# Spreading the cached-key loads of the sample attention over several weight steps, with a new VectorE cost for transposes

A Trainium2 kernel in Tile, reviewed for correctness before it was run.

## The reference

~~~python
import math
import jax, jax.numpy as jnp
from jax import lax
import numpy as np
D_MODEL = 2048
BATCH = 1
SEQ = 256
DEPTH = 1
DEC_BATCH = 8
DEC_SEQ = 8
PAST_LEN = 2048
PAGE_SIZE = 128
D_A = D_MODEL // 2
CHUNK = 128
SGU_GROUPS = 8
SGU_HEAD = D_A // SGU_GROUPS
D_B = D_MODEL // 2
CONV_WIDTH = 31
N_MEM = 256
N_MEM_HEADS = 4
D_C = D_MODEL // 2
MEM_HEAD_DIM = D_C // N_MEM_HEADS
N_BRANCH = 3
D_FF = 4 * D_MODEL
N_IN = 2 * D_A + 2 * D_B + D_C + N_BRANCH * D_MODEL
SPLITS = [D_A, 2 * D_A, 2 * D_A + D_B, 2 * D_A + 2 * D_B, 2 * D_A + 2 * D_B + D_C]
EPS = 1e-6
kernel_name = "gated_parallel_sgu_conformer_memattn_decoder_step"
def rms_norm(x, g):
    xf = x.astype(jnp.float32)
    y = xf * lax.rsqrt(jnp.mean(xf * xf, axis=-1, keepdims=True) + EPS)
    return (y * g.astype(jnp.float32)).astype(x.dtype)
def layer_norm(x, g, b):
    xf = x.astype(jnp.float32)
    mu = jnp.mean(xf, axis=-1, keepdims=True)
    xc = xf - mu
    y = xc * lax.rsqrt(jnp.mean(xc * xc, axis=-1, keepdims=True) + EPS)
    return (y * g.astype(jnp.float32) + b.astype(jnp.float32)).astype(x.dtype)
def mem_kv(mem, mem_norm_g, w_mem_kv):
    b = mem.shape[0]
    kv = rms_norm(mem, mem_norm_g) @ w_mem_kv
    k, v = jnp.split(kv, 2, axis=-1)
    return (k.reshape(b, N_MEM, N_MEM_HEADS, MEM_HEAD_DIM),
            v.reshape(b, N_MEM, N_MEM_HEADS, MEM_HEAD_DIM))
def causal_dwconv(c_ext, conv_w, conv_b):
    out = lax.conv_general_dilated(
        c_ext, conv_w[:, None, :].astype(c_ext.dtype), window_strides=(1,), padding='VALID',
        dimension_numbers=('NWC', 'WIO', 'NWC'), feature_group_count=D_B)
    return out + conv_b
def layer(x, mem_k, mem_v, conv_hist,
          attn_norm_g, w_in, b_gate, sgu_ln_g, sgu_ln_b, sgu_w, sgu_b, w_a_out,
          conv_w, conv_b, conv_ln_g, conv_ln_b, w_b_out, w_c_out, w_o,
          mlp_norm_g, w_up, w_down):
    bsz, s, _ = x.shape
    h = rms_norm(x, attn_norm_g)
    z = h @ w_in
    u, v, glu_a, glu_b, q, gates = jnp.split(z, SPLITS, axis=-1)
    u = jax.nn.gelu(u)
    v = layer_norm(jax.nn.gelu(v), sgu_ln_g, sgu_ln_b)
    n = min(s, CHUNK)
    vc = v.reshape(bsz, s // n, n, SGU_GROUPS, SGU_HEAD)
    w_s = sgu_w[:, :n, :n] * jnp.tril(jnp.ones((n, n), dtype=sgu_w.dtype))
    mixed = jnp.einsum('gts,bcsgh->bctgh', w_s, vc) + sgu_b[:, :n].T[None, None, :, :, None]
    y_a = (u * mixed.reshape(bsz, s, D_A)) @ w_a_out
    c = glu_a * jax.nn.sigmoid(glu_b)
    c_ext = jnp.concatenate([conv_hist.astype(c.dtype), c], axis=1)
    dc = causal_dwconv(c_ext, conv_w, conv_b)
    y_b = jax.nn.silu(layer_norm(dc, conv_ln_g, conv_ln_b)) @ w_b_out
    new_hist = c_ext[:, -(CONV_WIDTH - 1):]
    qh = q.reshape(bsz, s, N_MEM_HEADS, MEM_HEAD_DIM)
    scores = jnp.einsum('bshd,bmhd->bhsm', qh, mem_k).astype(jnp.float32) / math.sqrt(MEM_HEAD_DIM)
    probs = jax.nn.softmax(scores, axis=-1).astype(mem_v.dtype)
    o = jnp.einsum('bhsm,bmhd->bshd', probs, mem_v).reshape(bsz, s, D_C)
    y_c = o @ w_c_out
    g = jax.nn.sigmoid(gates + b_gate).reshape(bsz, s, N_BRANCH, D_MODEL)
    merged = g[:, :, 0] * y_a + g[:, :, 1] * y_b + g[:, :, 2] * y_c
    x = x + merged @ w_o
    h2 = rms_norm(x, mlp_norm_g)
    x = x + jnp.square(jax.nn.relu(h2 @ w_up)) @ w_down
    return x, new_hist, v
def setup_inputs(seed: int = 0) -> dict:
    key = jax.random.key(seed)
    ks = jax.random.split(key, 32)
    f32 = jnp.float32
    def nrm(k, shape, scale):
        return jax.random.normal(k, shape, f32) * scale
    return {
        "x_prompt": nrm(ks[0], (BATCH, SEQ, D_MODEL), 1.0),
        "x_sample": nrm(ks[1], (DEC_BATCH, DEC_SEQ, D_MODEL), 1.0),
        "mem_prompt": nrm(ks[2], (BATCH, N_MEM, D_MODEL), 1.0),
        "cache_mem_k": nrm(ks[3], (DEPTH, DEC_BATCH, N_MEM, N_MEM_HEADS, MEM_HEAD_DIM), 1.0),
        "cache_mem_v": nrm(ks[4], (DEPTH, DEC_BATCH, N_MEM, N_MEM_HEADS, MEM_HEAD_DIM), 1.0),
        "state_conv": nrm(ks[5], (DEPTH, DEC_BATCH, CONV_WIDTH - 1, D_B), 0.5),
        "attn_norm_g": 1.0 + nrm(ks[6], (DEPTH, D_MODEL), 0.02),
        "w_in": nrm(ks[7], (DEPTH, D_MODEL, N_IN), D_MODEL ** -0.5),
        "b_gate": nrm(ks[8], (DEPTH, N_BRANCH * D_MODEL), 0.02),
        "sgu_ln_g": 1.0 + nrm(ks[9], (DEPTH, D_A), 0.02),
        "sgu_ln_b": nrm(ks[10], (DEPTH, D_A), 0.02),
        "sgu_w": nrm(ks[11], (DEPTH, SGU_GROUPS, CHUNK, CHUNK), CHUNK ** -0.5),
        "sgu_b": 1.0 + nrm(ks[12], (DEPTH, SGU_GROUPS, CHUNK), 0.1),
        "w_a_out": nrm(ks[13], (DEPTH, D_A, D_MODEL), D_A ** -0.5),
        "conv_w": nrm(ks[14], (DEPTH, CONV_WIDTH, D_B), CONV_WIDTH ** -0.5),
        "conv_b": nrm(ks[15], (DEPTH, D_B), 0.02),
        "conv_ln_g": 1.0 + nrm(ks[16], (DEPTH, D_B), 0.02),
        "conv_ln_b": nrm(ks[17], (DEPTH, D_B), 0.02),
        "w_b_out": nrm(ks[18], (DEPTH, D_B, D_MODEL), D_B ** -0.5),
        "mem_norm_g": 1.0 + nrm(ks[19], (DEPTH, D_MODEL), 0.02),
        "w_mem_kv": nrm(ks[20], (DEPTH, D_MODEL, 2 * D_C), D_MODEL ** -0.5),
        "w_c_out": nrm(ks[21], (DEPTH, D_C, D_MODEL), D_C ** -0.5),
        "w_o": nrm(ks[22], (DEPTH, D_MODEL, D_MODEL), D_MODEL ** -0.5),
        "mlp_norm_g": 1.0 + nrm(ks[23], (DEPTH, D_MODEL), 0.02),
        "w_up": nrm(ks[24], (DEPTH, D_MODEL, D_FF), D_MODEL ** -0.5),
        "w_down": nrm(ks[25], (DEPTH, D_FF, D_MODEL), D_FF ** -0.5),
        "final_norm_g": 1.0 + nrm(ks[26], (D_MODEL,), 0.02),
    }
def reference(x_prompt, x_sample, mem_prompt, cache_mem_k, cache_mem_v, state_conv,
              attn_norm_g, w_in, b_gate, sgu_ln_g, sgu_ln_b, sgu_w, sgu_b, w_a_out,
              conv_w, conv_b, conv_ln_g, conv_ln_b, w_b_out, mem_norm_g, w_mem_kv,
              w_c_out, w_o, mlp_norm_g, w_up, w_down, final_norm_g):
    xp, xs = x_prompt, x_sample
    mk_p, mv_p, hist_p, hist_s, chunk_v_s = [], [], [], [], []
    for l in range(DEPTH):
        lw = (attn_norm_g[l], w_in[l], b_gate[l], sgu_ln_g[l], sgu_ln_b[l], sgu_w[l], sgu_b[l],
              w_a_out[l], conv_w[l], conv_b[l], conv_ln_g[l], conv_ln_b[l], w_b_out[l],
              w_c_out[l], w_o[l], mlp_norm_g[l], w_up[l], w_down[l])
        k_p, v_p = mem_kv(mem_prompt, mem_norm_g[l], w_mem_kv[l])
        zero_hist = jnp.zeros((xp.shape[0], CONV_WIDTH - 1, D_B), xp.dtype)
        xp, hp, _ = layer(xp, k_p, v_p, zero_hist, *lw)
        xs, hs, vs = layer(xs, cache_mem_k[l], cache_mem_v[l], state_conv[l], *lw)
        mk_p.append(k_p)
        mv_p.append(v_p)
        hist_p.append(hp)
        hist_s.append(hs)
        chunk_v_s.append(vs)
    y_prompt = rms_norm(xp, final_norm_g)
    y_sample = rms_norm(xs, final_norm_g)
    new_mem_k_prompt = jnp.stack(mk_p, axis=0)
    new_mem_v_prompt = jnp.stack(mv_p, axis=0)
    new_conv_state_prompt = jnp.stack(hist_p, axis=0)
    new_conv_state_sample = jnp.stack(hist_s, axis=0)
    new_chunk_v_sample = jnp.stack(chunk_v_s, axis=0)
    return (y_prompt, y_sample, new_mem_k_prompt, new_mem_v_prompt,
            new_conv_state_prompt, new_conv_state_sample, new_chunk_v_sample)
_first_inputs = setup_inputs
def setup_inputs(seed=0):
    import zlib
    import numpy as np
    out = dict(_first_inputs(seed))
    spreads = {}
    factors = {'b_gate': 8.0,
     'sgu_ln_g': 8.101,
     'sgu_ln_b': 8.314,
     'conv_b': 4.237,
     'conv_ln_g': 7.497,
     'conv_ln_b': 8.0,
     'mem_norm_g': 8.462,
     'mlp_norm_g': 3.375,
     'final_norm_g': 8.342,
     'cache_mem_k': 3.377,
     'cache_mem_v': 2.689,
     'sgu_b': 4.321}
    for name, (base, spread) in spreads.items():
        noise = np.random.default_rng([zlib.crc32(name.encode()), seed]).standard_normal(out[name].shape)
        drawn = base * np.exp(spread * noise) if base else spread * noise
        out[name] = __import__('jax').numpy.asarray(drawn.astype(out[name].dtype))
    for name, factor in factors.items():
        out[name] = (out[name] * factor).astype(out[name].dtype)
    return out
_narrow_inputs = setup_inputs
def setup_inputs(seed=0):
    out = dict(_narrow_inputs(seed))
    wider = {'sgu_ln_g': 3.2,
     'sgu_ln_b': 3.2,
     'conv_ln_g': 3.41,
     'conv_ln_b': 3.21,
     'final_norm_g': 3.25}
    for name, times in wider.items():
        mean = out[name].mean()
        out[name] = (mean + times * (out[name] - mean)).astype(out[name].dtype)
    return out
_drawn_inputs = setup_inputs
def setup_inputs(seed=0):
    import zlib
    import numpy as np
    out = dict(_drawn_inputs(seed))
    spreads = {}
    factors = {}
    for name, (base, spread) in spreads.items():
        noise = np.random.default_rng([zlib.crc32(name.encode()), seed]).standard_normal(out[name].shape)
        drawn = base * np.exp(spread * noise) if base else spread * noise
        out[name] = __import__('jax').numpy.asarray(drawn.astype(out[name].dtype))
    for name, factor in factors.items():
        out[name] = (out[name] * factor).astype(out[name].dtype)
    return out
~~~

## The kernel before

This version passed the check below.

Parts that the change does not touch are left out, as marked.

~~~python
from collections import defaultdict
from contextlib import ExitStack
import concourse.bass as bass
import concourse.tile as tile
from concourse import mybir
from concourse.masks import make_identity
from concourse._compat import with_exitstack
F32 = mybir.dt.float32
F32R = mybir.dt.float32r
AF = mybir.ActivationFunctionType
ALU = mybir.AluOpType
AX = mybir.AxisListType
D = 2048
NP, NS, NT = 256, 64, 320
DEPTH_LOAD = 4
RAW_BUFS = 3
DEPTH_SPLIT = 2
EPS = 1e-6
CONV_PACE = 0.75
WARM = 5
class PacedVector:
    HALF = ("tensor_scalar", "tensor_copy")
    def __init__(self, engine):
        self.engine = engine
        self.spent = 0.0
    def __getattr__(self, name):
        fn = getattr(self.engine, name)
        def call(*args, **kw):
            out = kw["out"] if "out" in kw else args[0]
            n = out.size() // out.partition_size()
            self.spent += 0.08 + n * (0.0006 if name in self.HALF else 0.00105)
            return fn(*args, **kw)
        return call
@with_exitstack
def decoder_step_kernel(
    ctx: ExitStack,
    tc: tile.TileContext,
    x_prompt, x_sample, mem_prompt, cache_k, cache_v, state_conv,
    attn_g, w_in, b_gate, sgu_ln_g, sgu_ln_b, sgu_w, sgu_b, w_a_out,
    conv_w, conv_b, conv_ln_g, conv_ln_b, w_b_out, mem_g, w_kv,
    w_c_out, w_o, mlp_g, w_up, w_down, final_g,
    y_prompt, y_sample, out_k, out_v, out_hist_p, out_hist_s, out_chunk_v,
):
    nc = tc.nc
    V = PacedVector(nc.vector)
    pool = ctx.enter_context(tc.tile_pool(name="sb", bufs=1))
    psum = ctx.enter_context(tc.tile_pool(name="ps", bufs=1, space=bass.MemoryType.PSUM))
    counter = [0]
    def sb(shape, tag, dt=F32, bufs=1, name=None):
        counter[0] += 1
        return pool.tile(shape, dt, tag=tag, name=f"{name or tag}_{counter[0]}", bufs=bufs)
    def ps_main(shape):
        counter[0] += 1
        return psum.tile(shape, F32, tag="main", name=f"acc_{counter[0]}", bufs=6)
    def ps_misc(shape):
        counter[0] += 1
        return psum.tile(shape, F32, tag="misc", name=f"misc_{counter[0]}", bufs=2)
    def tmp():
        return sb([128, NT], "tr", bufs=3)
    def f32(ap):
        return ap.bitcast(F32)
    def split(hi, lo, src):
        nc.scalar.activation(hi, src, AF.Copy)
        V.tensor_tensor(out=lo, in0=src, in1=f32(hi), op=ALU.subtract)
    def split_scaled(hi, lo, src, g):
        nc.scalar.activation(hi, src, AF.Copy, scale=g)
        V.scalar_tensor_tensor(
            out=lo, in0=src, scalar=g, in1=f32(hi), op0=ALU.mult, op1=ALU.subtract
        )
    delayed = []
    clock = [0]
    def after(n, fn):
        delayed.append((clock[0] + n, fn))
    def run_delayed():
        clock[0] += 1
        due = [d for d in delayed if d[0] <= clock[0]]
        for d in due:
            delayed.remove(d)
            d[1]()
    def newton(r, v, t):
        V.tensor_tensor(out=t, in0=r, in1=r, op=ALU.mult)
        V.tensor_tensor(out=t, in0=t, in1=v, op=ALU.mult)
        V.tensor_scalar(t, t, -0.5, 1.5, op0=ALU.mult, op1=ALU.add)
        V.tensor_tensor(out=r, in0=r, in1=t, op=ALU.mult)
    def flush():
        while delayed:
            delayed.pop(0)[1]()
    def rstd_chain(v, r, t, sums, scale, then=None, gap=1, between=()):
        V.tensor_scalar(v, sums, scale, EPS, op0=ALU.mult, op1=ALU.add)
        def root():
            nc.scalar.activation(r, v, AF.Sqrt)
        def invert():
            V.reciprocal(r, r)
        def refine():
            newton(r, v, t())
            if then:
                then()
        for k, fn in enumerate((root, invert, refine)):
            if gap:
                after((k + 1) * gap, fn)
            else:
                fn()
                for other in between[k:k + 1]:
                    other()
    def rstd_row(v, sums, scale):
        r = sb([128, NT], "rstd")
        rstd_chain(v, r, tmp, sums, scale)
        return r
    def rstd_col(sums, scale, n=1, then=None, gap=1, between=()):
        c = sb([128, 3, 4], "rs", bufs=2)
        v, t, r = c[:, 0, :n], c[:, 1, :n], c[:, 2, :n]
        rstd_chain(v, r, lambda: t, sums, scale, then, gap, between)
        return r
    groups = []
    def add_group(src, k0, nk, n0, kind, key):
        groups.append(dict(src=src, k0=k0, nk=nk, n0=n0, kind=kind, key=key))
    win = w_in[0]
    for n in range(2):
# ... lines 119 to 151 left out
    NH = len(halves)
# ... lines 153 to 155 left out
    def pieces(j):
        return (slice(0, 1), slice(1, 2)) if j == 0 else (slice(0, 2),)
    def load_to(i):
        while issued[0] <= min(i, NH - 1):
# ... lines 160 to 162 left out
            r0 = (g["k0"] + 2 * h) * 128
            src = g["src"][r0:r0 + 256, g["n0"]:g["n0"] + 512].rearrange("(k p) n -> p k n", p=128)
            for ks in pieces(j):
                nc.sync.dma_start(t[:, ks], src[:, ks])
            raws[j] = t
            issued[0] += 1
# ... lines 169 to 190 left out
    def split_to(i):
        while issued[1] <= min(i, NH - 1):
            j = issued[1]
            issued[1] += 1
            split_alloc(j)
            if halves[j][0]["src"] is win:
                for k in range(2):
                    split_part(j, k)
            else:
                nc.scalar.activation(parts[j][0], parts[j][1], AF.Copy)
    def residue_to(i):
        while issued[2] <= min(i, NH - 1):
            j = issued[2]
            issued[2] += 1
            residue_alloc(j)
            if halves[j][0]["src"] is win:
                for k in range(2):
                    residue_part(j, k)
            else:
                hi, t, lo = parts[j]
                V.tensor_tensor(out=lo, in0=t, in1=f32(hi), op=ALU.subtract)
    side = defaultdict(list)
    def spread(lo, hi, steps):
        slots = [i for i in range(lo, hi) if not ends[i]] or [lo]
        for s, fn in enumerate(steps):
            side[slots[s * len(slots) // len(steps)]].append(fn)
    def later(at, fn):
        side[at].append(fn)
    S = {}
    def prologue():
        rest = sb([104, 128], "tr", bufs=3, name="vrows")
        S["rest"] = rest
        ag = sb([16, 128], "tr", bufs=3, name="agrows")
        nc.sync.dma_start(ag, attn_g[0].rearrange("(r c) -> r c", c=128))
        xn = sb([128, 2, D], "T1", name="xn")
        xs = sb([64, D], "T2", name="xs")
        xp_v = x_prompt[0].rearrange("(t p) d -> p t d", p=128)
        xs_v = x_sample.rearrange("b s d -> (b s) d")
        def x_load(c0, w):
            cs = slice(c0, c0 + w)
            nc.sync.dma_start(xn[:, :, cs], xp_v[:, :, cs])
            nc.sync.dma_start(xs[:, cs], xs_v[:, cs])
        S["x_load"] = x_load
        for j, (c0, w) in enumerate(((0, 256), (256, 256), (512, 512))):
# ... lines 235 to 249 left out
        S["col"] = {"attn_g": 104}
        for name, src, n in (
            ("mlp_g", mlp_g, 16), ("mem_g", mem_g, 16), ("b_gate", b_gate, 48),
            ("conv_b", conv_b, 8), ("conv_ln_g", conv_ln_g, 8), ("conv_ln_b", conv_ln_b, 8),
        ):
            nc.gpsimd.dma_start(rest[r0:r0 + n, :], src[0].rearrange("(r c) -> r c", c=128))
            S["col"][name] = r0
            r0 += n
# ... lines 258 to 281 left out
    def early_steps():
# ... lines 283 to 293 left out
        def sq_step(c, i):
            a, p, c0 = S["toks"][i]
            d = sb([128, 512], "at", bufs=3)
            nc.scalar.activation(
                d[:p], a[:, 512 * c:512 * (c + 1)], AF.Square, accum_out=S["xss"][:p, i, c:c + 1]
# ... lines 299 to 303 left out
        def spread_step():
            for i, (a, p, c0) in enumerate(S["toks"]):
                b = ss[i] = sb([128, 128], "at", bufs=3)
                V.tensor_copy(b[:p], ss["r"][:p, i:i + 1].to_broadcast([p, 128]))
        def row_step():
# ... lines 309 to 320 left out
    def conv_setup():
# ... lines 322 to 327 left out
        for g in range(2):
            nc.sync.dma_start(
                hist[:, g], state_conv[0, 4 * g:4 * g + 4].rearrange("b t c -> (b t) c")
            )
        nc.sync.dma_start(cwn, conv_w[0])
        nc.sync.dma_start(out_hist_s[0, :, 0:14, :], state_conv[0, :, 8:22, :])
        for t in cx:
            nc.gpsimd.memset(t[:, :, 0:30], 0.0)
# ... lines 336 to 363 left out
    def conv_step(ct, w):
# ... lines 365 to 368 left out
        wc = S["cw"][:, ct, w:w + 1]
        for out, src in ((o, c[:, w:w + NP]), (os_, cs[:, :, w:w + 8])):
            if w == 0:
                V.tensor_scalar(out, src, wc, col("conv_b", ct), op0=ALU.mult, op1=ALU.add)
            else:
                V.scalar_tensor_tensor(
                    out=out, in0=src, scalar=wc, in1=out, op0=ALU.mult, op1=ALU.add
                )
    def conv_state_steps():
        ident = S["ident"]
        steps = []
        def prompt(g):
            p = ps_misc([128, 4, 128])
            for i in range(4):
                nc.tensor.transpose(p[:, i], cx_of(4 * g + i)[:, 158:286], ident)
            t = sb([128, 512], "at", bufs=3)
            nc.scalar.activation(t, p.rearrange("p a b -> p (a b)"), AF.Copy)
            nc.gpsimd.dma_start(out_hist_p[0, 0, :, 512 * g:512 * (g + 1)], t[98:128, :])
        def sample(g):
            p = ps_misc([128, 4, 128])
            d = sb([128, 4, 128], "at", bufs=3)
            for i in range(4):
                c = cx_of(4 * g + i)[:, 286:590].rearrange("p (b w) -> p b w", w=38)
# ... lines 392 to 394 left out
            for i in range(4):
                nc.tensor.transpose(p[:, i], d[:, i], ident)
            t = sb([128, 512], "at", bufs=3)
            nc.scalar.activation(t, p.rearrange("p a b -> p (a b)"), AF.Copy)
            for b in range(8):
# ... lines 400 to 406 left out
    def conv_ln_steps():
# ... lines 408 to 428 left out
        def sq_step(c0, c1):
            for c in range(c0, c1):
                if c == 0:
                    nc.scalar.activation(st["acc"], dc[:, 0], AF.Square)
                else:
                    t = tmp()
                    nc.scalar.activation(t, dc[:, c], AF.Square)
# ... lines 436 to 498 left out
    TOKW = (0, 128, 192)
# ... lines 500 to 506 left out
    def v_ln_steps():
# ... lines 508 to 516 left out
        def rstd():
            st["r"] = rstd_col(st["mv"][:, :, 1], 1.0, 3)
        def scale(tt, half):
            if tt == 0 and half == 0:
                flush()
            cs = slice(512 * half, 512 * (half + 1))
            v = vn[tt][:, cs]
            V.scalar_tensor_tensor(
# ... lines 525 to 530 left out
            )
            if tt == 2 and half == 1:
                nc.gpsimd.dma_start(
                    out_chunk_v[0].rearrange("b s c -> (b s) c"), vn[2][64:128, :]
# ... lines 535 to 539 left out
    def mix_step(g):
        vn, sgub, u = S["vnat"], S["sgub"], S["u"][:, g]
        p = ps_misc([128, 512])
        cs = slice(128 * g, 128 * (g + 1))
        for c in range(2):
            nc.tensor.matmul(
# ... lines 546 to 569 left out
    def mem_load(i):
# ... lines 571 to 573 left out
        t = sb([128, 2, 1024], ("T7", "T4a")[i], name="mem")
        nc.sync.dma_start(
            t, mem_prompt[0, :, 1024 * i:1024 * (i + 1)].rearrange("(t p) d -> p t d", p=128)
        )
        S["mem"][i] = t
    def mem_sq_step(i, t):
        for c in range(2):
            d = sb([128, 512], "at", bufs=3)
            src = S["mem"][i][:, t, 512 * c:512 * (c + 1)]
            acc = sb([128, 1], "ss", bufs=3)
            nc.scalar.activation(d, src, AF.Square, accum_out=acc)
            tot = S["mss"][:, 0, t:t + 1]
            if i == 0 and c == 0:
                V.tensor_copy(tot, acc)
            else:
                V.tensor_tensor(out=tot, in0=tot, in1=acc, op=ALU.add)
        if i == 1 and t == 1:
# ... lines 591 to 606 left out
        if n == 0 and t == 0:
            S["kT"] = sb([128, 8, 256], "T7", name="kT")
        p = ps_misc([128, 4, 128])
        heads = kn.rearrange("p (h i j) -> p h j i", h=2, j=2)
        for j in range(4):
            nc.tensor.transpose(p[:, j], heads[:, j // 2, j % 2], S["ident"])
        nc.scalar.activation(S["kT"][:, 4 * n:4 * n + 4, 128 * t:128 * (t + 1)], p, AF.Copy)
    def attn_prompt_steps(h):
        st = {}
        kt = (2 * h, 2 * h + 1)
        def scores():
            if h == 0:
                S["ob"] = sb([128, 2, 8, NT], "T2", F32R, name="ob")
            st["sc"] = ps_misc([128, 2, 256])
            for t in range(2):
                for j in range(2):
                    nc.tensor.matmul(
                        st["sc"][:, t], S["q"][:, kt[j], 128 * t:128 * (t + 1)],
                        S["kT"][:, kt[j]], start=(j == 0), stop=(j == 1),
                    )
            after(1, peak)
            after(2, soft)
            after(3, scale)
        def peak():
            mx = sb([128, 2], "mx", bufs=2)
            V.reduce_max(mx, st["sc"], axis=AX.X)
            st["nb"] = sb([128, 2], "nb", bufs=2)
            V.tensor_scalar(st["nb"], mx, -1.0 / 16, None, op0=ALU.mult)
        def soft():
            st["p"] = sb([128, 2, 256], "at", bufs=3)
            st["sm"] = sb([128, 2], "sm", bufs=2)
            for t in range(2):
                nc.scalar.activation(
                    st["p"][:, t], st["sc"][:, t], AF.Exp, bias=st["nb"][:, t:t + 1],
                    scale=1.0 / 16, accum_out=st["sm"][:, t:t + 1],
                )
        def scale():
            r = sb([128, 2], "rr", bufs=2)
            V.reciprocal(r, st["sm"])
            for t in range(2):
                V.tensor_scalar(st["p"][:, t], st["p"][:, t], r[:, t:t + 1], None, op0=ALU.mult)
        def tr():
            pp = ps_misc([128, 2, 256])
            for mt in range(2):
                for t in range(2):
                    nc.tensor.transpose(
                        pp[:, mt, 128 * t:128 * (t + 1)],
                        st["p"][:, t, 128 * mt:128 * (mt + 1)], S["ident"],
                    )
            st["pT"] = sb([128, 2, 256], "at", bufs=3)
            nc.scalar.activation(st["pT"], pp, AF.Copy)
        def pv():
            o = ps_misc([128, 2, 256])
            for j in range(2):
                for mt in range(2):
                    nc.tensor.matmul(
                        o[:, j], S["vn"][:, mt, 128 * kt[j]:128 * (kt[j] + 1)],
                        st["pT"][:, mt], start=(mt == 0), stop=(mt == 1),
                    )
            split(S["ob"][:, 0, 2 * h:2 * h + 2, 0:NP], S["ob"][:, 1, 2 * h:2 * h + 2, 0:NP], o)
        return [scores, tr, pv]
    cache_seq = []
    for g in range(2):
        cache_seq += [("k", 4 * g + b) for b in range(4)] + [("v", 4 * g + b) for b in range(4)]
    cache_tiles = {}
    cache_next = [0]
    def cache_load():
        j = cache_next[0]
        if j >= len(cache_seq):
            return
        cache_next[0] += 1
        kind, b = cache_seq[j]
        t = sb([128, 2, 1024], ("T7", "T4a")[j % 2], name="cache")
        cache_tiles[(kind, b)] = t
        if kind == "v":
            src = cache_v[0, b].rearrange("m h d -> m (h d)")
            nc.gpsimd.dma_start(t, src.rearrange("(t p) c -> p t c", p=128))
            return
        rows = t.rearrange("p t (m h e) -> p (t m h) e", m=4, h=4)
        src = cache_k[0, b].rearrange("(k m) h (q e) -> q k (m h) e", k=32, q=4)
        for q in range(4):
            nc.sync.dma_start(rows[32 * q:32 * (q + 1)], src[q])
    def attn_sample_steps(g):
        st = {}
        steps = []
        def tr_k(b, i):
            rows = cache_tiles[("k", b)].rearrange(
                "p t (m h i j) -> p h j (t m) i", m=4, h=4, j=2
            )
            if i == 0:
                st["kT"] = sb([128, 8, 256], "T4b", name="kTb")
            for kt in range(4 * i, 4 * i + 4):
                V.transpose(
                    st["kT"][:, kt].rearrange("p (k m) -> p m k", k=32), rows[:, kt // 2, kt % 2]
                )
            if i == 1:
                cache_tiles.pop(("k", b))
                cache_load()
        def scores(b):
            sc = ps_misc([128, 512])
            for j in range(2):
                for h in range(4):
                    nc.tensor.matmul(
                        sc[32 * h:32 * h + 32, 0:256],
                        S["q"][:, 2 * h + j, NP + 32 * g:NP + 32 * g + 32],
                        st["kT"][:, 2 * h + j], start=(j == 0), stop=(j == 1),
                    )
            nb = sb([128, 2], "nb", bufs=2)
            sm = sb([128, 2], "sm", bufs=2)
            p = st["p"] = tmp()
            def peak():
                mx = sb([128, 2], "mx", bufs=2)
                V.reduce_max(mx[:, 0:1], sc[:, 0:256], axis=AX.X)
                V.tensor_scalar(nb[:, 0:1], mx[:, 0:1], -1.0 / 16, None, op0=ALU.mult)
            def soft():
                nc.scalar.activation(
                    p[:, 0:256], sc[:, 0:256], AF.Exp, bias=nb[:, 0:1], scale=1.0 / 16,
                    accum_out=sm[:, 0:1],
                )
            def scale():
                r = sb([128, 2], "rr", bufs=2)
                V.reciprocal(r[:, 0:1], sm[:, 0:1])
                V.tensor_scalar(
                    p[:, 0:256], p[:, 0:256], r[:, 0:1], S["mask"][:, b % 4:b % 4 + 1],
                    op0=ALU.mult, op1=ALU.mult,
                )
            after(1, peak)
            after(2, soft)
            after(3, scale)
        def tr_p(b):
            b4 = b % 4
            pp = ps_misc([128, 2, 256])
            for mt in range(2):
                nc.tensor.transpose(
                    pp[:, 0, 128 * mt:128 * (mt + 1)], st["p"][:, 128 * mt:128 * (mt + 1)], S["ident"]
                )
            if b4 % 2 == 0:
                st[("pT", b4 // 2)] = sb([128, 2, 256], "at", bufs=3)
            nc.scalar.activation(st[("pT", b4 // 2)][:, b4 % 2], pp[:, 0], AF.Copy)
        def pv(b):
            b4 = b % 4
            v = cache_tiles[("v", b)]
            if b4 == 0:
                st["o"] = ps_misc([128, 512])
            for mt in range(2):
                for h in range(4):
                    nc.tensor.matmul(
                        st["o"][32 * h:32 * h + 32, 0:256],
                        st[("pT", b4 // 2)][:, b4 % 2, 128 * mt + 32 * h:128 * mt + 32 * h + 32],
                        v[:, mt, 256 * h:256 * (h + 1)],
                        start=(b4 == 0 and mt == 0), stop=(b4 == 3 and mt == 1),
                    )
            cache_tiles.pop(("v", b))
            cache_load()
            if b4 == 3:
                st["os"] = tmp()
                nc.scalar.activation(st["os"][:, 0:256], st["o"][:, 0:256], AF.Copy)
        def fin():
            pp = ps_misc([128, 2, 256])
            for j in range(2):
                nc.tensor.transpose(
                    pp[:, j, 0:128], st["os"][:, 128 * j:128 * (j + 1)], S["ident"]
                )
            ob = S["ob"]
            for j in range(2):
                src = pp[:, j, 0:128].rearrange("p (h c) -> p h c", h=4)
                hi = ob[:, 0].rearrange("p (h j) t -> p h j t", j=2)[:, :, j, NP + 32 * g:NP + 32 * g + 32]
                lo = ob[:, 1].rearrange("p (h j) t -> p h j t", j=2)[:, :, j, NP + 32 * g:NP + 32 * g + 32]
                split(hi, lo, src)
        def T(b):
            return [lambda i=i: tr_k(b, i) for i in range(2)]
# ... lines 778 to 807 left out
    def final_step(n, tt):
# ... lines 809 to 811 left out
        flat = p.rearrange("p a b -> p (a b)")
        cs = slice(512 * n, 512 * (n + 1))
        d = sb([128, 512], "at", bufs=3)
        nc.scalar.activation(d, flat, AF.Square, accum_out=S["fss"][:, tt, n:n + 1])
        V.tensor_tensor(out=yn_of(tt)[:, cs], in0=flat, in1=S["fg"][:, cs], op=ALU.mult)
    def final_tile(m):
        p = (ps_misc if m % 2 else ps_main)([128, 512])
        for tt in range(3):
            nc.tensor.transpose(
# ... lines 821 to 823 left out
    def final_sums(m, p):
        for tt in range(3):
            src = p[:, 128 * tt:128 * (tt + 1)]
            acc = S["fss"][:, tt, 3 + m - 12:4 + m - 12]
            d = sb([128, 512], "at", bufs=3)[:, :128]
            nc.scalar.activation(d, src, AF.Square, accum_out=acc)
    def final_gain(m, p, tts=(0, 1, 2)):
        cs = slice(128 * m, 128 * (m + 1))
        for tt in tts:
            V.tensor_tensor(
# ... lines 834 to 836 left out
    def final_out(tiles):
# ... lines 838 to 851 left out
        ):
            cs = slice(c0, c0 + w)
            y, rc = yn_of(tt)[:, cs], r[:, tt:tt + 1]
            if k % 3 == 1:
                nc.scalar.activation(y, y, AF.Copy, scale=rc)
            else:
                V.tensor_scalar(y, y, rc, None, op0=ALU.mult)
            k += 1
            if tt < 2:
                nc.sync.dma_start(y_prompt[0, 128 * tt:128 * (tt + 1), cs], y)
            else:
                nc.sync.dma_start(ys[:, cs], y[64:128])
    def operand(key, kk):
        kind = key[0]
# ... lines 866 to 882 left out
    def evac(key, mi, acc):
# ... lines 884 to 886 left out
        if kind in ("glu_b", "v", "gA", "gB", "gC"):
            if kind == "gC":
                if m == 0:
                    S["mg"] = sb([128, 16, NT], "T1", name="mg")
                g = S["mg"][:, m]
            else:
                g = gate[mi] = sb([128, NT], "sg", bufs=4)
            def nonlin():
# ... lines 895 to 897 left out
                elif kind == "glu_b":
                    act(g, g, AF.Sigmoid)
                else:
                    act(g, g, AF.Sigmoid, bias=col("b_gate", 16 * "ABC".index(kind[1]) + m))
            if kind == "glu_b":
# ... lines 903 to 946 left out
        if kind == "wo":
            if m == 0:
                S["sqacc"] = sb([128, NT], "lnacc", name="sqacc")
            r = res_of(m)
            t = tmp() if m else S["sqacc"]
            hi, lo = S["hh"][:, m], S["hl"][:, m]
            g = col("mlp_g", m)
            def add():
                tt(r, r, a, ALU.add)
                act(hi, r, AF.Copy, scale=g)
                act(t, r, AF.Square)
            def lower():
                V.scalar_tensor_tensor(
                    out=lo, in0=r, scalar=g, in1=f32(hi), op0=ALU.mult, op1=ALU.subtract
                )
                if m:
                    tt(S["sqacc"], S["sqacc"], t, ALU.add)
            return [add, lower]
        if kind == "up":
            if m == 0:
                S["ah"] = sb([128, 16, NT], "T1", F32R, name="ah")
                S["al"] = [sb([128, 8, NT], t, F32R, name="al") for t in ("T4a", "T4b")]
            t = tmp()
            hi, lo = S["ah"][:, m % 16], S["al"][m % 16 // 8][:, m % 8]
            def relu2():
                V.scalar_tensor_tensor(
                    out=t, in0=t, scalar=0.0, in1=t, op0=ALU.max, op1=ALU.mult
                )
                act(hi, t, AF.Copy)
            return [
                lambda: tt(t, a, S["rstd2"], ALU.mult), relu2,
                lambda: tt(lo, t, f32(hi), ALU.subtract),
            ]
        r = res_of(m % 16)
        return [lambda: tt(r, r, a, ALU.add)]
    pending = []
    def advance():
        for item in list(pending):
            item.pop(0)()
            if not item:
                pending.remove(item)
    def evac_kv(n, t, acc):
        r = S["mrstd"][:, t:t + 1]
        cs = slice(512 * (n % 2), 512 * (n % 2 + 1))
        if n < 2:
            dst = sb([128, 512], "at", bufs=3)
            i0 = first[("kv", n)] + 8
            side[i0].append(lambda: kT_step(n, t, dst))
        else:
            if n == 2 and t == 0:
                S["vn"] = sb([128, 2, 1024], "T4a", name="vn")
            dst = S["vn"][:, t, cs]
        nc.scalar.activation(dst, acc, AF.Copy, scale=r)
        out = out_k if n < 2 else out_v
        nc.gpsimd.dma_start(
            out[0, 0, 128 * t:128 * (t + 1)].rearrange("m h d -> m (h d)")[:, cs], dst
        )
    with tc.manual_schedule():
        prologue()
        f = first
        for i in range(1, 6):
            spread(i, i + 1, [lambda m=m: x_in_step(m) for m in (2 * i + 4, 2 * i + 5)])
        squares, stats = early_steps()
        spread(0, 4, squares)
        later(4, stats[0])
        for fn in [lambda: None] * 3 + [stats[1]]:
            later(6, fn)
        later(7, stats[2])
        later(5, lambda: spread(8, 16, conv_setup()))
        taps = [(ct, w) for ct in range(8) for w in range(31)]
        ready = {0: first[("glu_a", 0)] + 9, 4: first[("glu_a", 1)] + 9}
        b0 = first[("glu_a", 1)] + 9
        later(b0, lambda: spread(b0 + 1, b0 + 9, conv_state_steps()))
        q0, kv0, u0, c0 = f[("q", 0)], f[("kv", 0)], f[("u", 0)], f[("gC", 0)]
        v0, w0, a1, g0 = f[("v", 0)], f[("wC", 0)], f[("gA", 0)], f[("gB", 0)]
        later(16, lambda: mem_load(0))
        later(17, lambda: mem_load(1))
        spread(q0 - 10, q0, [lambda i=i, t=t: mem_sq_step(i, t) for i in range(2) for t in range(2)])
        spread(q0, q0 + 16, [lambda k=k: mem_tr_step(k) for k in range(16)])
        def attn_begin():
            hs = [attn_prompt_steps(h) for h in range(4)]
            (s0, t0, v0_), (s1, t1, v1), (s2, t2, v2), (s3, t3, v3) = hs
            steps = [s0, s1, t0, t1, v0_, s2, v1, s3, t2, t3, v2, v3]
            def loads():
                cache_load()
                cache_load()
            nop = lambda: None
            a, fin_a = attn_sample_steps(0)
            b, fin_b = attn_sample_steps(1)
            steps += [loads, nop, nop] + a + b[:2] + [fin_a] + b[2:] + [nop, fin_b]
            spread(c0 + 1, v0 + 7, steps)
        later(c0, attn_begin)
        later(v0 + 7, vnat_alloc)
        later(v0 + 7, lambda: spread(v0 + 8, v0 + 15, sgu_setup()))
        later(w0 + 2, lambda: spread(w0 + 3, w0 + 13, v_ln_steps()))
        spread(w0 + 12, a1 + 6, [lambda g=g: mix_step(g) for g in range(8)])
        spread(a1 + 1, a1 + 9, [lambda g=g: ya_step(g) for g in range(8)])
        ln0 = g0 - 24
        def ln_begin():
            steps, st = conv_ln_steps()
            steps += [lambda: None] * 2 + [lambda c=c: silu_step(c, st) for c in range(8)]
            spread(ln0 + 1, g0, steps)
        later(ln0, ln_begin)
        spread(g0, g0 + 7, [lambda c=c: yb_step(c) for c in range(8)])
        wo0 = f[("wo", 0)]
        spread(wo0, wo0 + 32, [lambda m=m: x_back_step(m) for m in range(16)])
        up0 = f[("up", 0)]
        later(up0 + 3, mlp_rstd)
        later(up0 + 40, final_load)
        for n in range(3):
            d0 = f[("down", 12 + n)] + 8
            spread(d0, d0 + 3, [lambda n=n, tt=tt: final_step(n, tt) for tt in range(3)])
        backlog = 0.0
        def span(i):
            return 3.2 if halves[i][0]["kind"] == "T" else 2.6
        def pace(i, p, n):
            while taps and i >= ready[taps[0][0] // 4 * 4]:
                late = i >= ln0 or (taps[0][0] < 4 and i >= u0 + 6)
                if not late and backlog + V.spent > CONV_PACE * span(i) * (p + 1) / n:
                    break
                conv_step(*taps.pop(0))
        def fill(i, p, n, busy):
            run_delayed()
            k = -(-len(side[i]) // (n - p))
            for _ in range(k):
                side[i].pop(0)()
            if not busy:
                pace(i, p, n)
        accs, last_tiles = {}, {}
        for i, (g, h) in enumerate(halves):
            if i:
                load_to(i + DEPTH_LOAD)
            V.spent = 0.0
            if i:
                split_to(i + DEPTH_SPLIT)
                residue_to(i + DEPTH_SPLIT - 1)
            key = g["key"]
            hi, _, lo = parts.pop(i)
            last = h == g["nk"] // 2 - 1
            if i == 0:
                for mi in range(4):
                    accs[mi] = ps_main([128, 512])
                for k in range(2):
                    for xs_, ws in ((0, hi), (1, hi), (0, lo)):
                        for mi in range(4):
                            nc.tensor.matmul(
                                accs[mi][:, :NT], ws[:, k, 128 * mi:128 * (mi + 1)],
                                operand(key, k)[xs_], start=(k == 0 and xs_ == 0 and ws is hi),
                                stop=False,
                            )
                    x_in_step(2 + 2 * k)
                    x_in_step(3 + 2 * k)
                    split_to(1 + k)
                    residue_to(1 + k)
                    if k == 0:
                        load_to(4)
                        S["x_load"](1536, 512)
            elif g["kind"] == "T":
                for mi in range(4):
                    if h == 0:
                        accs[mi] = ps_main([128, 512])
                    a = accs[mi][:, :NT]
                    c = 2 * (mi % 2) + mi // 2 if key[0] == "q" else mi
                    ms = slice(128 * c, 128 * (c + 1))
                    for k in range(2):
                        kk = 2 * h + k
                        xh, xl = operand(key, kk)
                        nc.tensor.matmul(a, hi[:, k, ms], xh, start=(kk == 0), stop=False)
                        nc.tensor.matmul(a, hi[:, k, ms], xl, start=False, stop=False)
                        nc.tensor.matmul(
                            a, lo[:, k, ms], xh, start=False, stop=(last and k == 1)
                        )
                    if last:
                        stages = evac(key, mi, accs[mi])
                        stages.pop(0)()
                        advance()
                        if stages:
                            pending.append(stages)
                        if i == NH - 1:
                            for m in {1: (12,), 2: (13,), 3: (14, 15)}.get(mi, ()):
                                last_tiles[m] = final_tile(m)
                                final_sums(m, last_tiles[m])
                                if m > 12:
                                    final_gain(m - 1, last_tiles[m - 1])
                    if mi == (3 if last else 1):
                        residue_to(i + DEPTH_SPLIT)
                    if not last:
                        advance()
                    fill(i, mi, 4, last)
            else:
                for t in range(2):
                    if h == 0:
                        accs[t] = ps_main([128, 512])
                    ms = slice(128 * t, 128 * (t + 1))
                    for k in range(2):
                        kk = 2 * h + k
                        mh, ml = S["mh"][:, kk, ms], S["ml"][:, kk, ms]
                        nc.tensor.matmul(accs[t], mh, hi[:, k], start=(kk == 0), stop=False)
                        nc.tensor.matmul(accs[t], mh, lo[:, k], start=False, stop=False)
                        nc.tensor.matmul(
                            accs[t], ml, hi[:, k], start=False, stop=(last and k == 1)
                        )
                    advance()
                    if t == 0:
                        residue_to(i + DEPTH_SPLIT)
                    if last:
                        evac_kv(key[1], t, accs[t])
                    fill(i, t, 2, last)
            while side[i]:
                side[i].pop(0)()
            backlog = max(0.0, backlog + V.spent - span(i))
        final_out(last_tiles)
        left = [i for i in side if side[i]]
        assert not left, left
_INS = ['x_prompt', 'x_sample', 'mem_prompt', 'cache_mem_k', 'cache_mem_v', 'state_conv', 'attn_norm_g',
# ... lines 1162 to 1164 left out
_OUTS = [((1, 256, 2048), 'float32'), ((8, 8, 2048), 'float32'), ((1, 1, 256, 4, 256), 'float32'),
         ((1, 1, 256, 4, 256), 'float32'), ((1, 1, 30, 1024), 'float32'), ((1, 8, 30, 1024), 'float32'),
         ((1, 8, 8, 1024), 'float32')]
def kernel(**inputs):
# ... lines 1169 to 1175 left out
    for name in _INS:
        a = _np.ascontiguousarray(inputs[name])
        arrays[f"in_{name}_dram"] = a
        args.append(nc.dram_tensor(f"in_{name}_dram", a.shape, _mybir.dt.from_np(a.dtype), kind="ExternalInput").ap())
    for i, (shape, dtype) in enumerate(_OUTS):
        dt = _mybir.dt.from_np(_np.dtype(dtype))
        args.append(nc.dram_tensor(f"out_{i}_dram", shape, dt, kind="ExternalOutput").ap())
# ... lines 1183 to 1188 left out
~~~

## The change

The four DMAs that bring in one batch of cached keys used to be issued together on the sync queue, in front of the weight loads. This version issues one quarter per half-group step through `later`, and `S["quarter"]` keeps successive key tiles from overlapping, so the weight stream is disturbed less. Four more empty steps after `loads` give the first key tile time to arrive. `PacedVector` also charges VectorE transposes their own higher rate, so the convolution taps are paced more accurately.

~~~diff
--- before.py
+++ after.py
@@ -18,18 +18,18 @@
 EPS = 1e-6
 CONV_PACE = 0.75
 WARM = 5
 class PacedVector:
-    HALF = ("tensor_scalar", "tensor_copy")
+    RATE = {"tensor_scalar": 0.0006, "tensor_copy": 0.0006, "transpose": 0.0023}
     def __init__(self, engine):
         self.engine = engine
         self.spent = 0.0
     def __getattr__(self, name):
         fn = getattr(self.engine, name)
         def call(*args, **kw):
             out = kw["out"] if "out" in kw else args[0]
             n = out.size() // out.partition_size()
-            self.spent += 0.08 + n * (0.0006 if name in self.HALF else 0.00105)
+            self.spent += 0.08 + n * self.RATE.get(name, 0.00105)
             return fn(*args, **kw)
         return call
 @with_exitstack
 def decoder_step_kernel(
@@ -683,10 +683,13 @@
             nc.gpsimd.dma_start(t, src.rearrange("(t p) c -> p t c", p=128))
             return
         rows = t.rearrange("p t (m h e) -> p (t m h) e", m=4, h=4)
         src = cache_k[0, b].rearrange("(k m) h (q e) -> q k (m h) e", k=32, q=4)
+        at = max(S["half"], S.get("quarter", 0))
         for q in range(4):
-            nc.sync.dma_start(rows[32 * q:32 * (q + 1)], src[q])
+            part = slice(32 * q, 32 * (q + 1))
+            later(at + 1 + q, lambda q=q, p=part: nc.sync.dma_start(rows[p], src[q]))
+        S["quarter"] = at + 4
     def attn_sample_steps(g):
         st = {}
         steps = []
         def tr_k(b, i):
@@ -1032,9 +1035,9 @@
                 cache_load()
             nop = lambda: None
             a, fin_a = attn_sample_steps(0)
             b, fin_b = attn_sample_steps(1)
-            steps += [loads, nop, nop] + a + b[:2] + [fin_a] + b[2:] + [nop, fin_b]
+            steps += [loads] + [nop] * 6 + a + b[:2] + [fin_a] + b[2:] + [nop, fin_b]
             spread(c0 + 1, v0 + 7, steps)
         later(c0, attn_begin)
         later(v0 + 7, vnat_alloc)
         later(v0 + 7, lambda: spread(v0 + 8, v0 + 15, sgu_setup()))
@@ -1076,8 +1079,9 @@
         for i, (g, h) in enumerate(halves):
             if i:
                 load_to(i + DEPTH_LOAD)
             V.spent = 0.0
+            S["half"] = i
             if i:
                 split_to(i + DEPTH_SPLIT)
                 residue_to(i + DEPTH_SPLIT - 1)
             key = g["key"]
~~~

## The check

The check is the build for the chip, then a run in the instruction-level simulator with its race detector on. The run must end, and the outputs must be finite and agree with the reference within bounds. The ways it can end:

A. it passes
B. a data race: two accesses to the same memory (SBUF, PSUM or DRAM) that nothing orders, a PSUM bank conflict among them
C. a semaphore race: a wait that different increments can meet, or an increment or clear that is not ordered with a wait and can change what the wait sees
D. deadlock or hang: instructions wait on each other for ever, whether the build finds the cycle, the simulator stops, or the run times out
E. NaN or inf turns up in an output or on the way
F. wrong values: finite, but they differ from the reference by more than the check allows
G. a read of memory that was never written or still holds another tile's data, or an access out of bounds
H. the build refuses the kernel: no space, an operand or instruction that the hardware rules do not allow, or a check of the builder such as low-precision accumulation
I. the chip stops the program with an error

## The review, before the run

**Safe places**
- `RATE.get(name, 0.00105)` only changes how many convolution taps `pace` emits per step. The `late` condition still forces the taps out in order.
- `S["half"] = i` is set before any side step of half i runs. `attn_begin` runs at c0, so the key exists.
- The lambda binds `q` and `p` as defaults. `rows` and `src` belong to one call of `cache_load`, so there is no late-binding fault.
- `at + 1 + q` is always later than the current half, so no entry is stranded. The `left` assertion should hold.
- Quarter slices, shapes and dtypes are unchanged. The value loads are still issued at once on gpsimd.

**Doubtful place: key DMAs against `tr_k`**

`cache_load` now creates the tile and puts it in `cache_tiles` at once, but its writes are traced one to four halves later or more. `tr_k` finds the tile in the dictionary whether or not those writes exist. The framework orders a read only after writes already traced. A quarter traced after the transpose becomes a write-after-read and supplies no data to it.

The program must therefore place all four quarters before `tr_k(b, 0)`. Nothing enforces this. Only the spacing of the steps can.

**Counting steps**
- The visible pieces are 12 prompt steps, `loads`, 6 nops and two sample groups.
- Each sample group needs at least 8 `tr_k`, 4 `scores`, 4 `tr_p` and 4 `pv`.
- With `fin_a`, one nop and `fin_b`, the total is at least 62 steps.
- gC has four groups of eight halves. If v follows gC directly, `spread(c0 + 1, v0 + 7, steps)` covers 38 halves. Leaving out four group ends gives 34 slots, or about 1.8 steps per slot.

**First tile, k0**
- `loads` is step 12, slot index 6, half c0+8.
- The k0 quarters go to c0+9 through c0+12, and the k1 quarters to c0+13 through c0+16.
- `tr_k(0, 0)` is step 19, index 10, half c0+12.
- Its entry was put in `side[c0+12]` by `spread` at c0. The last quarter was appended at c0+8, and `fill` pops from the front.
- The transpose therefore precedes the DMA for partitions 96 to 127, yet it reads all 128 partitions of `rows`.

**Later tiles are worse**
- Keys arrive one per four halves. They are consumed about every four steps, which is little more than two halves.
- k1 is transposed around c0+14, when only its first quarter has been issued.

**Second group, k4**
- Two calls in `loads`, four in `tr_k` and then `pv` for v0, v1 and v2 make k4 (index 8 of `cache_seq`) the tile requested by `pv(2)`.
- Its quarters fall in the four halves after that.
- `a + b[:2]` puts `tr_k(4, 0)` straight after the end of `a`, about two steps, or one to two halves, after `pv(2)`.
- The added nops sit only after `loads` and cannot help here.
- If other groups lie between gC and v and the range is longer, k0 may survive, but k4 still has far too little room.

**What the read finds**

T7 and T4a each have one buffer. They previously held the prompt's `kT` and `vn`, then earlier cache tiles. The unwritten partitions still carry the earlier tile's bytes, which the simulator refuses to let a new tile read.

**Alternative outcomes**

A tile could be transposed before its first write, while a value load for the same tag is traced ahead of that write. For example, v0 could claim T7 before k2 does. The slot order is then inverted, and the build could report a deadlock. Wrong values or NaN are less likely, because the stale read is checked directly.

The least trusted line is `later(at + 1 + q, ...)`, read against the unchanged step order in `attn_sample_steps`.

Chances: A 6%, B 3%, C 1%, D 21%, E 3%, F 3%, G 58%, H 5%, I 0%.

Forecast: G

## The result

The version read memory that it had not written, or went out of bounds.

~~~text
RuntimeError: Attempt to read data for sbuf tensor cache_542_3962 (id: 436) accessed memory that's potentially conflicting with
  - cache_496_3547 (line 51, id: 396)
~~~

## The repair

A later version passed the same check. Against the failing version:

~~~diff
--- before.py
+++ after.py
@@ -12,18 +12,19 @@
 AX = mybir.AxisListType
 D = 2048
 NP, NS, NT = 256, 64, 320
 DEPTH_LOAD = 4
 RAW_BUFS = 3
 DEPTH_SPLIT = 2
 EPS = 1e-6
 CONV_PACE = 0.75
 WARM = 5
+QUARTER = (0, 1)
 class PacedVector:
     RATE = {"tensor_scalar": 0.0006, "tensor_copy": 0.0006, "transpose": 0.0023}
     def __init__(self, engine):
         self.engine = engine
         self.spent = 0.0
     def __getattr__(self, name):
         fn = getattr(self.engine, name)
         def call(*args, **kw):
             out = kw["out"] if "out" in kw else args[0]
@@ -678,23 +679,23 @@
         kind, b = cache_seq[j]
         t = sb([128, 2, 1024], ("T7", "T4a")[j % 2], name="cache")
         cache_tiles[(kind, b)] = t
         if kind == "v":
             src = cache_v[0, b].rearrange("m h d -> m (h d)")
             nc.gpsimd.dma_start(t, src.rearrange("(t p) c -> p t c", p=128))
             return
         rows = t.rearrange("p t (m h e) -> p (t m h) e", m=4, h=4)
         src = cache_k[0, b].rearrange("(k m) h (q e) -> q k (m h) e", k=32, q=4)
-        at = max(S["half"], S.get("quarter", 0))
+        at = max(S["half"] + 1, S.get("quarter", 0))
         for q in range(4):
             part = slice(32 * q, 32 * (q + 1))
-            later(at + 1 + q, lambda q=q, p=part: nc.sync.dma_start(rows[p], src[q]))
-        S["quarter"] = at + 4
+            later(at + (q + QUARTER[b > 1]) // 2, lambda q=q, p=part: nc.sync.dma_start(rows[p], src[q]))
+        S["quarter"] = at + 2
     def attn_sample_steps(g):
         st = {}
         steps = []
         def tr_k(b, i):
             rows = cache_tiles[("k", b)].rearrange(
                 "p t (m h i j) -> p h j (t m) i", m=4, h=4, j=2
             )
             if i == 0:
                 st["kT"] = sb([128, 8, 256], "T4b", name="kTb")
@@ -1030,19 +1031,19 @@
             hs = [attn_prompt_steps(h) for h in range(4)]
             (s0, t0, v0_), (s1, t1, v1), (s2, t2, v2), (s3, t3, v3) = hs
             steps = [s0, s1, t0, t1, v0_, s2, v1, s3, t2, t3, v2, v3]
             def loads():
                 cache_load()
                 cache_load()
             nop = lambda: None
             a, fin_a = attn_sample_steps(0)
             b, fin_b = attn_sample_steps(1)
-            steps += [loads] + [nop] * 6 + a + b[:2] + [fin_a] + b[2:] + [nop, fin_b]
+            steps += [loads] + [nop] * 6 + a + [nop, nop, fin_a, nop, nop, nop] + b + [nop, fin_b]
             spread(c0 + 1, v0 + 7, steps)
         later(c0, attn_begin)
         later(v0 + 7, vnat_alloc)
         later(v0 + 7, lambda: spread(v0 + 8, v0 + 15, sgu_setup()))
         later(w0 + 2, lambda: spread(w0 + 3, w0 + 13, v_ln_steps()))
         spread(w0 + 12, a1 + 6, [lambda g=g: mix_step(g) for g in range(8)])
         spread(a1 + 1, a1 + 9, [lambda g=g: ya_step(g) for g in range(8)])
         ln0 = g0 - 24
         def ln_begin():
~~~

## Which parts matter

Each of these was run through the same check:

- only the part of the repair at lines 21 to 21 (from `class PacedVector:`) of the failing version: read memory that it had not written, or went out of bounds, as before
- only the part of the repair at lines 1039 to 1039 (from `steps += [loads] + [nop] * 6 + a + b[:2] + [fin_a] + b[2:] + [nop, fin`) of the failing version: read memory that it had not written, or went out of bounds, as before
- the repair without its part at lines 687 to 691 (from `at = max(S["half"], S.get("quarter", 0))`) of the failing version: read memory that it had not written, or went out of bounds, as before
- the repair without its part at lines 1039 to 1039 (from `steps += [loads] + [nop] * 6 + a + b[:2] + [fin_a] + b[2:] + [nop, fin`) of the failing version: read memory that it had not written, or went out of bounds, as before

## Why

**The fault.** `cache_load` still puts a key tile in `cache_tiles` at once, but its four DMAs are now queued in `side` for later halves:

`later(at + 1 + q, lambda q=q, p=part: nc.sync.dma_start(rows[p], src[q]))`

With `S["quarter"] = at + 4`, each key tile takes four halves, and the next key tile starts only after them. The consumer did not change. `tr_k` takes the tile from the dictionary and transposes all 128 partitions of `rows`, whether or not the four writes have been emitted.

A read is ordered only behind writes emitted before it. A quarter emitted after the transpose is ordered behind that read, so it cannot supply its data. The partitions it should have filled still belong to the earlier tile in the slot, and the simulator refuses the read. A quarter due in the same half as the transpose is also too late when the transpose was listed there earlier, because `later` appends and `fill` pops from the front.

**Which tile.** Both names in the message begin with `cache_`. The first cache tile takes tag T7 after the tile named `kT`, and the second takes T4a after the one named `vn`. The reader is therefore neither of the first two key tiles. Value tiles are still loaded by one DMA emitted with the tile, so the reader is one of the keys of batches 2 to 7. The message does not say which, nor how many quarters were missing.

Counting `cache_load` calls shows how tight the second group is:
- Two calls come from `loads`, four from `tr_k` of batches 0 to 3, and then one from each `pv`.
- Index 8 of `cache_seq`, the key of batch 4, is thus requested by `pv(2)`.
- Its quarters come in the four halves after that at the earliest. Batch 5, requested by `pv(3)`, waits behind them.
- `a + b[:2]` starts the second group straight after the first. The six empty steps after `loads` give this place no time.

**The repair.** It has two active parts:
- The pacing lines emit about two quarters per half. For batches 0 and 1 the offsets are 0, 0, 1, 1. For the others they are 0, 1, 1, 2, with `S["quarter"] = at + 2`.
- The steps line puts five empty steps and `fin_a` between `a` and `b`, so the second group's first keys have time to arrive.

The repair without the pacing lines still fails, the repair without the steps line still fails, and the steps line alone fails. Both parts are needed. Empty steps placed after `a` give no time to reads inside `a`, so the failure without them points to the second group; no message is shown for that run.

The added `QUARTER` line only supplies a constant and changes nothing alone. The `RATE` table and `S["half"] = i` stay as they were.

The two parts cure the fault for this schedule, since every quarter is now emitted before its transpose. They add no check: `tr_k` still trusts the spacing, and a change in the step count could bring the fault back. A guard in `tr_k` that first emits any outstanding quarters of its tile, and takes them off `side` so that they are not emitted twice, would tie the two together (not run).

The order of the groups and the make-up of `a` and `b` are in lines left out, so the exact halves cannot be counted.

## On a chip

By the code, it would do harm: the transpose is placed ahead of the DMA, so VectorE would read the earlier tile's bytes for the missing partitions, and that batch's scores and `y_sample` would be wrong. No chip run is shown, and nothing shown says the chip would report it.

## The review in hindsight

The review named the right letter and cause. The deciding step was "The program must therefore place all four quarters before `tr_k(b, 0)`. Nothing enforces this." It also traced the batch 4 key to `pv(2)` and said that the nops after `loads` "cannot help here". The run of the repair without its steps line fits that, though its message is not shown.

One flaw lies in the section on the first tile, which concludes "The transpose therefore precedes the DMA for partitions 96 to 127". That rests on v following gC directly. The review marked this as a condition, and the lines that would settle it are left out. The tool's message contradicts the conclusion: the slot's earlier holder is a `cache` tile, while the first two key tiles follow `kT` and `vn`. The same doubt falls on "k1 is transposed around c0+14". The argument from the second group also used the rate of steps per half, but depended far less on that count, and should have come first.

## What to carry to other kernels

When a load is split and its parts are put off to later steps, find every reader of the tile and count that the last part is emitted before the first read, for each tile and not only the first. Empty steps added at the start of a sequence do not help tiles requested in its middle. Compare the rate at which tiles arrive with the rate at which they are used, and check the joins between groups separately: here both the pace and the join had to change.
